# A change to a kernel

A Trainium2 kernel in raw Bass. Each change is traced through the code before it is run; then its result is given, and at the end why.

## The inputs

From the reference program:

~~~python
D_MODEL = 1024
BATCH = 1
SEQ = 256
DEPTH = 2
N_META = 16
GRID_W = 64
BLOCK = 128
FRONT_PAD = BLOCK - N_META
EPS = 1e-6
D_FF = 4 * D_MODEL
A_HEADS = 4
A_DK = 128
A_DV = 128
A_CHUNK = 64
A_CONV = 5
A_QKW = A_HEADS * A_DK
A_VW = A_HEADS * A_DV
B_HEADS = 8
B_KV = 2
B_HD = 64
B_WIN = 128
B_QW = B_HEADS * B_HD
B_KVW = B_KV * B_HD
C_HEADS = 8
C_KV = 2
C_HD = 128
C_QW = C_HEADS * C_HD
C_KVW = C_KV * C_HD
ROPE_THETA = 10000.0
MIX_AB = A_VW + B_QW
AB_SIZES = (A_QKW, A_QKW, A_VW, A_VW, 2 * A_HEADS, 2 * A_HEADS, B_QW, B_KVW, B_KVW)
IN_AB = sum(AB_SIZES)
IN_C = C_QW + 2 * C_KVW
N_MEM = 256
NEG_INF = -1e30
HEAD_DIM = 64
ROPE_DIM = HEAD_DIM // 4
ROPE_THETA_2 = 500000.0
A_HEADS_2 = 8
A_WIDTH = A_HEADS_2 * HEAD_DIM
MOBA_BLOCK = 256
MOBA_TOPK = 3
MOBA_QCHUNK = 32
B_GROUPS = 8
B_WIDTH = B_GROUPS * HEAD_DIM
GMLP_CHUNK = 128
GLA_HEADS = 4
GLA_DK = (D_MODEL // 2) // GLA_HEADS
GLA_DV = D_MODEL // GLA_HEADS
GLA_LOWRANK = 16
GLA_TAU = 16.0
GLA_CHUNK = 64
def setup_inputs(seed=0):
    out = dict(first_inputs(seed))
    for name, value in second_inputs(seed + 1).items():
        if name != "x":
            out[name + "_2"] = value
    return out
def setup_inputs(seed=0):
    import zlib
    import numpy as np
    out = dict(_drawn_inputs(seed))
    spreads = {}
    factors = {'attn_norm_g': 3.498,
     'a_out_norm_g': 5.881,
     'b_q_norm_g': 8.0,
     'b_k_norm_g': 8.0,
     'b_sink': 8.0,
     'c_q_norm_g': 8.0,
     'c_k_norm_g': 8.0,
     'norm_mix_2': 3.08,
     'norm_mem_q_2': 8.0,
     'norm_mem_kv_2': 8.0,
     'norm_ffn_2': 3.991,
     'ev_q_gain_2': 8.0,
     'ev_k_gain_2': 8.0,
     'ev_b_s_2': 8.0,
     'ev_ln_g_2': 8.0,
     'ev_ln_b_2': 8.0,
     'od_b_g_2': 8.0,
     'od_o_gain_2': 7.978,
     'xa_q_gain_2': 8.0,
     'xa_k_gain_2': 8.0}
    for name, (base, spread) in spreads.items():
        noise = np.random.default_rng([zlib.crc32(name.encode()), seed]).standard_normal(out[name].shape)
        drawn = base * np.exp(spread * noise) if base else spread * noise
        out[name] = jnp.asarray(drawn.astype(out[name].dtype))
    for name, factor in factors.items():
        out[name] = (out[name] * factor).astype(out[name].dtype)
    return out
~~~

## The kernel

This version passes the check below. Parts that the changes do not touch are left out, as marked.

~~~python
from contextlib import ExitStack
import numpy as np
import concourse.bass as bass
from concourse import mybir
F32, F32R, I32 = mybir.dt.float32, mybir.dt.float32r, mybir.dt.int32
ALU, ACT, AX = mybir.AluOpType, mybir.ActivationFunctionType, mybir.AxisListType
P = 128
D = 1024
KD = D // P
NMETA, SEQ, GRID_W = 16, 256, 64
T = NMETA + SEQ
REAL = slice(NMETA, T)
TILES = [(0, NMETA), (NMETA, NMETA + P), (NMETA + P, T)]
WINDOW = 128
BLOCK = 512
HALF = BLOCK // 2
# ... lines 17 to 25 left out
TILE = 64
# ... lines 27 to 69 left out
    for level in range(LEVELS):
# ... lines 71 to 86 left out
class Phase:
    def __init__(self, first, blocks, up=None, down=None, token_blocks=(), done=None):
        self.first, self.blocks, self.n, self.up, self.down = first, blocks, len(blocks), up, down
        self.token_blocks, self.done = token_blocks, done
def weight_plan(w):
    phases, at = {}, 0
    def cols(x, c, width=BLOCK, rows=slice(None), into=0):
        return (into, width, x[rows, c:c + width].rearrange("(k p) n -> p k n", p=P))
    def add(name, blocks, **more):
        nonlocal at
        phases[name] = Phase(at, blocks, **more)
        at += len(blocks)
    x = w["w_in_ab"][0]
# ... lines 100 to 106 stand in the diff
        blocks = [[(0, BLOCK, up[0])]]
        for i in range(N_UNITS):
            if i + 1 < N_UNITS:
                blocks.append([(0, BLOCK, up[i + 1])])
            blocks.append([(None, 0, down[i])])
        add(f"mlp{layer}", blocks, up=up, down=down)
    relu_mlp(0)
    x = w["w_qkv_c"][0]
    add("c_kv", [[cols(x, 1024)]], done=(1, 2, 4, 4))
    add("c_q", [[cols(x, c)] for c in (0, BLOCK)])
    add("c_out", [[cols(w["w_out_c"][0], c)] for c in (0, BLOCK)])
    relu_mlp(1)
    def second(layer):
# ... lines 120 to 128 left out
        gu, down = w["ffn_w_gu_2"][layer], w["ffn_w_down_2"][layer]
# ... lines 130 to 149 left out
def program(nc, w, out):
    phases, n_blocks = weight_plan(w)
    (_, C), (_, E) = shape_constants()
    (cw, ew) = (sum(n for _, n in C.values()), sum(n for _, n in E.values()))
    with ExitStack() as ctx:
        def sb(name, shape, dtype=F32):
            return ctx.enter_context(nc.sbuf_tensor(name, shape, dtype))
        def sem(name):
            return ctx.enter_context(nc.semaphore(name))
        raw = sb("raw", [P, 2, KD, BLOCK])
        w_hi = sb("w_hi", [P, 4, KD * P], F32R)
        w_lo = sb("w_lo", [P, 4, KD * P], F32R)
        hidden = sb("hidden", [P, KD, T])
# ... lines 163 to 165 left out
        a_hi, a_lo = sb("a_hi", [P, KD, T], F32R), sb("a_lo", [P, KD, T], F32R)
# ... lines 167 to 178 left out
        tile_bank = [ctx.enter_context(nc.psum_tensor(f"ps{i}", [P, 512], F32)) for i in range(4)]
        score_banks = ctx.enter_context(nc.psum_tensor("ps45", [P, 2, 512], F32))
        b4, b5 = score_banks[:, 0], score_banks[:, 1]
        b6, b7 = (ctx.enter_context(nc.psum_tensor(f"ps{i}", [P, 512], F32)) for i in (6, 7))
# ... lines 183 to 221 left out
        CHAINS = ((2, 1), (1, 0), (1, 1), (2, 0))
        FIRST = ((0, 0), (0, 1))
# ... lines 224 to 258 left out
        gu, gv, gt = area(mx, 7168, 4, SEQ), area(mx, 8192, 2, BLOCK), area(mx, 9216, 2, BLOCK)
# ... lines 260 to 278 left out
        tile_summed, tile_read = sem("tile_summed"), sem("tile_read")
# ... lines 280 to 296 left out
        M = {n: sem(n) for n in (
            "ab_turned ab_turn_read conv_done d_blocks d_copied d_cum d_cum_read d_diff d_dm d_egr d_first d_gate_exp d_gates d_gk d_kdec "
            "d_kn d_kq d_n d_nn d_o1 d_o d_o_read d_qe d_rows d_s d_s_kept d_s_read d_tiles d_turned d_v d_vnew d_w d_w_copied d_wk "
            "d_wk_copied d_x d_x5 d_x6 d_xt d_y d_yt f_ready f_t f_w f_w_copied f_x f_xt f_y "
            "q_meta sink_meta d_sq d_qsum d_rs d_normed g_ln g_mixed g_n g_read g_sq g_stat gelu kv_dup l_att l_attc l_e1 l_exp l_gate l_ks "
            "l_q l_qc l_qx l_off l_offc l_low l_lowc l_w_high l_w_low l_o l_oc l_qk l_scan rope_angle rope_sin silu_done silu_r ws_read "
            "ws_turned ").split()}
        landed_at, tile_at, wide, quarter_done, so_far = [], [0], [], [], [0, 0]
# ... lines 305 to 312 left out
        LOOP_BLOCKS, LOOP_TILES, LOOP_LANDED, LOOP_UNITS = 4, 24, 32, 2
# ... lines 314 to 321 left out
        def quarter(part, b, q):
            return part[:, q].rearrange("p (k n) -> p k n", n=(2 if wide[b] else 1) * P)
# ... lines 324 to 337 left out
        def g_out(c):
            return gt[:, c].rearrange("p (g i) -> p g i", g=4)
# ... lines 340 to 347 left out
        WINDOW_UNITS, AB_BEFORE = 17, 2
# ... lines 349 to 356 stand in the diff
        TOP = 6
        def prepared(chain):
# ... lines 359 to 364 stand in the diff
            s, e = TILES[chain[0]]
            return s, e, e - s
# ... lines 367 to 377 stand in the diff
            at_ = 0
            for c, (s, e) in enumerate(TILES):
                for d in range(2):
                    if (c, d) == chain:
                        return at_, 4 * (e - s)
                    at_ += 4 * (e - s)
        def inverse(chain):
            at_, n = chain_place(chain)
            return inner[:, 2176 + at_:2176 + at_ + n]
        def inner_product(chain):
            at_, n = chain_place(chain)
# ... lines 389 to 394 left out
        def off_blocks(d, b):
            low, high = slice(0, b), slice(b, 2 * b)
            for at_ in range(0, P, 2 * b):
                rows, cols = (low, high) if d == 0 else (high, low)
# ... lines 399 to 415 left out
        def first_of(name):
            return phases[name].first
# ... lines 418 to 465 left out
        def _(pe):
            op = [0]
            def split_ready(b, q, g=None):
                pe.wait_ge(low_split, looped(4 * b + q + 1, 4 * LOOP_BLOCKS, g))
# ... lines 470 to 495 left out
            def tile_t(b, t, x, ts, ready=None, g=None):
                split_ready(b, t, g)
                bank_free(b, t, g)
                transposed_tile(t, x, ts, tile_bank[t], ready).then_inc(tile_summed, 1)
            def block_wide(b, first, chunks, ts, ready, g=None):
                n = ts.stop - ts.start
                for t in range(8):
                    if t % 2 == 0:
                        split_ready(b, t // 2, g)
                    bank_free(b, t, g)
                    cols = slice(t % 2 * P, (t % 2 + 1) * P)
                    hi, lo = quarter(w_hi, b, t // 2), quarter(w_lo, b, t // 2)
                    for k in range(chunks):
                        if t == 0:
                            pe.wait_ge(operand_split, looped(ready + k + 1, 4 * LOOP_UNITS, g))
                        at_k = (first + k) % KD
                        pe.matmul(tile_bank[t % 4][:, 0:n], hi[:, k, cols], a[0][:, at_k, ts], start=k == 0, stop=False)
                        pe.matmul(tile_bank[t % 4][:, 0:n], hi[:, k, cols], a[1][:, at_k, ts], start=False, stop=False)
                        mm = pe.matmul(tile_bank[t % 4][:, 0:n], lo[:, k, cols], a[0][:, at_k, ts], start=False,
                                       stop=k == chunks - 1)
                    mm.then_inc(tile_summed, 1)
# ... lines 517 to 519 left out
            def tile_v(b, t, x, offset):
# ... lines 521 to 523 left out
                at_ = offset + t % 2 * P
                token_tile(t // 2 * 2, 2, P, x, slice(at_, at_ + P), tile_bank[t], 0).then_inc(tile_summed, 1)
# ... lines 526 to 558 left out
            def head_norms(units, swap=None, between=None):
                base, r0 = hn[0], ropes[0]
# ... lines 561 to 579 left out
            def attention(units, following, between=None):
# ... lines 581 to 634 left out
                if following is not None:
                    pe.wait_ge(tile_read, tile_at[first_of(following)])
# ... lines 637 to 679 left out
            def out_product(name, ts, ready):
                for i in range(phases[name].n):
                    block_t(phases[name].first + i, a, ts, ready=ready if i == 0 else None)
# ... lines 683 to 696 left out
            def mlp_swiglu(name, layer, ts):
# ... lines 698 to 707 left out
                block_wide(b, start // P, LAST_ROWS[layer] // P, ts, base + start // P)
                op[0] += D_FF2 // P
            def chunks_ready(n=KD):
                op[0] += n
                return [op[0] - n + k + 1 for k in range(n)]
            def delta_rows(chain):
                c, d = chain
                s, e, n = tokens_of(chain)
                for h, hs in enumerate(heads_of(n)):
# ... lines 717 to 722 stand in the diff
            def delta_queries(chain):
                s, e, n = tokens_of(chain)
                pe.wait_ge(M["d_diff"], prepared(chain))
                pe.wait_ge(M["d_egr"], prepared(chain))
                for h, hs in enumerate(heads_of(n)):
                    mm = pe.matmul(query_bank(chain)[0:n, hs], qkv[:, 4 + h, s:e], qkv[:, h, s:e], start=True, stop=True)
                mm.then_inc(M["d_kq"], 1)
            def delta_first(chain):
                c, d = chain
                s, e, n = tokens_of(chain)
# ... lines 733 to 737 left out
                for h, hs in enumerate(heads_of(n)):
                    mm = pe.matmul(query_bank(chain)[0:n, hs], qkv[:, 4 + h, s:e], qkv[:, h, s:e], start=True, stop=True)
# ... lines 740 to 753 stand in the diff
                    mm.then_inc(M["f_w"], 1)
# ... lines 755 to 761 stand in the diff
                                      start=True, stop=True)
                    for hs in heads_of(NMETA):
                        mm = pe.matmul(first_bank(d, 5)[0:NMETA, hs], wt[0, d][0:NMETA, hs], x[0:NMETA, hs],
                                       start=True, stop=True)
                    mm.then_inc(M["f_y"], 1)
            def chain_w(level, chain):
# ... lines 768 to 774 stand in the diff
                    if level < TOP:
                        for block in tiles():
                            mm = pe.matmul(bank[block, h * TILE:(h + 1) * TILE], nn[chain][block, columns(h, block)],
                                           xt_tiles[chain][block, h], start=True, stop=True)
                    else:
                        (rows, cols), = off_blocks(chain[1], TILE)
                        mm = pe.matmul(bank[cols, h * TILE:(h + 1) * TILE], nn[chain][rows, columns(h, cols)],
                                       xt_tiles[chain][rows, h], start=True, stop=True)
                mm.then_inc(M["d_w"], 1)
# ... lines 784 to 789 stand in the diff
                if level < TOP - 1:
# ... lines 791 to 819 left out
            def key_product(chain):
                n = tokens_of(chain)[2]
                pe.wait_ge(M["d_kn"], KEY_NORMS.index(chain) + 1)
# ... lines 823 to 826 left out
            def state_product(chain, old):
                n = tokens_of(chain)[2]
                pe.wait_ge(M["d_wk_copied"], KEY_NORMS.index(chain) + 1)
# ... lines 830 to 833 left out
            def state_update(chain):
                n = tokens_of(chain)[2]
                pe.wait_ge(M["d_kdec"], KEY_DECAYS.index(chain) + 1)
                pe.wait_ge(M["d_vnew"], VALUES.index(chain) + 1)
# ... lines 838 to 841 left out
            def inner_output(chain, start, stop):
                n = tokens_of(chain)[2]
                pe.wait_ge(M["d_vnew"], VALUES.index(chain) + 1)
# ... lines 845 to 848 left out
            def state_output(chain, old):
# ... lines 850 to 877 stand in the diff
                    for chain in CHAINS:
# ... lines 879 to 1011 left out
            full = slice(0, T)
# ... lines 1013 to 1022 left out
            def kvb_tile(t):
                split_ready(b, t if t < 2 else 3)
                bank_free(b, t)
                transposed_tile(t, u, full, tile_bank[t]).then_inc(tile_summed, 1 if t < 2 else 2)
# ... lines 1027 to 1037 left out
            for m, h in window_units():
                lo, hi = TILES[m]
# ... lines 1040 to 1048 left out
            def window_step(k):
# ... lines 1050 to 1058 left out
                if j in (0, 1):
                    if j == 0:
                        pe.wait_ge(tile_read, tile_at[first_of("ab_out")])
# ... lines 1062 to 1071 left out
            def delta_turn(i, m, source):
# ... lines 1073 to 1076 left out
                for h in range(A_HEADS):
                    mm = pe.transpose(tile_bank[i % 4][0:e - s, h * P:(h + 1) * P], qkv[:, source + h, s:e], ident)
                mm.then_inc(M["d_turned"], 1)
            def delta_decays():
                pe.wait_ge(M["d_gates"], 1)
                for c, (s, e) in enumerate(TILES):
                    n = e - s
                    for d in range(2):
                        mm = pe.matmul(b6[0:n, 8 * c + 4 * d:8 * c + 4 * d + 4], table(("tri_f", "tri_b")[d])[0:n, 0:n],
                                       decay[0:n, c, 4 * d:4 * d + 4], start=True, stop=True)
                mm.then_inc(M["d_cum"], 1)
            attention(units, None, between=window_step)
# ... lines 1089 to 1095 stand in the diff
                for k in range(lo, hi):
                    turn_rows((b4, b5), [(m * P, P, mem_rows[:, m, k * P:k * P + P]) for m in range(2)])
            def query_swap(n):
                pe.wait_ge(tile_read, tile_at[first_of("c_q")] + n + 1)
                if n >= 2:
                    pe.wait_ge(query_turned, n - 1)
                pe.matmul((b6, b7)[n % 2][:, 0:SEQ], turn_gain, qc[:, n], start=True, stop=True).then_inc(query_swapped, 1)
            def head_sum(n):
                query_sum((b5, tile_bank[0])[n // 4], [(2 * (n % 4) + m, [head_sq[:, n % 2, m * P:m * P + P]]) for m in range(2)])
            def key_swap(i):
# ... lines 1106 to 1108 left out
                pe.matmul(b4[:, 0:T], table("swap_pairs"), hn_n[:, i, 0:T], start=True, stop=True).then_inc(hn_swapped, 1)
            def query_step(n):
# ... lines 1111 to 1120 left out
                if n == 7:
                    pe.wait_ge(tile_read, tile_at[first_of("c_q") + 1] + 1)
# ... lines 1123 to 1125 left out
            for t in range(2):
                split_ready(b, t)
                bank_free(b, t)
                transposed_tile(t, u, full, tile_bank[t], ready if t == 0 else None).then_inc(tile_summed, 1)
# ... lines 1130 to 1137 left out
            token_tile(2, 2, P, u, slice(144, 144 + P), tile_bank[2], HALF).then_inc(tile_summed, 1)
            memory_turns(4, 6)
            bank_free(b, 3)
            token_tile(2, 2, P, u, slice(0, P), tile_bank[3], 0).then_inc(tile_summed, 1)
# ... lines 1142 to 1176 left out
            for layer in range(2):
# ... lines 1178 to 1180 left out
                if layer == 0:
# ... lines 1182 to 1186 left out
                    def query_swap(n):
# ... lines 1188 to 1190 left out
                        pe.matmul((b6, b7)[n % 2][:, 0:SEQ], turn_gain, mq[:, n], start=True, stop=True).then_inc(query_swapped, 1)
# ... lines 1192 to 1246 left out
                if layer == 0:
                    pe.wait_ge(hn_ln, hn[0])
                    pe.wait_ge(tile_read, tile_at[first_of("xkv0")])
# ... lines 1250 to 1300 left out
                def last_sums(k):
                    if k == 1:
                        pe.wait_ge(tile_read, tile_at[first_of(f"x_out{layer}")])
# ... lines 1304 to 1312 left out
        def _(act):
# ... lines 1314 to 1319 left out
            def split_high(b, q, g=None):
                if b >= n_blocks:
                    return
                if q == 0:
                    act.wait_ge(raw_in[b % 2], looped(landed_at[b], LOOP_LANDED, g))
                if b >= 1:
                    act.wait_ge(tile_summed, looped(quarter_done[b - 1][q], LOOP_TILES, g))
                act.activation(quarter(w_hi, b, q), raw_quarter(b, q), ACT.Copy).then_inc(high_split, 1)
# ... lines 1328 to 1465 left out
            def pair_result(v):
                m, j = EV_PAIRS[v]
                act.wait_ge(pair_summed, v + 1)
                act.activation(product[0][:, j, 16 + m * P:16 + (m + 1) * P], b7[:, 0:P], ACT.Copy).then_inc(operand_high, 1)
                op[0] += 1
            def residual(name, norm, ts):
                def evac(i, t):
                    finish_chunk(4 * i + t, norm, (tile_read, tile_at[phases[name].first + i] + t + 1), ts)
                stream(name, evac)
            ff = [0]
            def mlp_relu(name, norm, ts):
# ... lines 1477 to 1482 left out
                def down(b, g=None):
                    for q in range(4):
                        split_high(b + 1, q, g)
# ... lines 1486 to 1497 left out
            def closing_down(b, norm, ts):
                for k in range(KD):
                    if norm is not None:
                        finish_chunk(k, norm, (tile_read, tile_at[b] + k + 1), ts)
                    if k % 2 == 1:
                        split_high(b + 1, k // 2)
# ... lines 1504 to 1533 left out
            def first_square(k):
# ... lines 1535 to 1539 left out
                act.activation(squares[:, f % 2], hidden[:, k], ACT.Square).then_inc(squared, 1)
# ... lines 1541 to 1611 left out
            def decays(chain):
                (c, d), n = chain, tokens_of(chain)[2]
                dh = slice(4 * d, 4 * d + 4)
                act.wait_ge(M["d_diff"], prepared(chain))
                act.activation(dm[chain][0:n, 0:4 * n], dm[chain][0:n, 0:4 * n], ACT.Exp).then_inc(M["d_dm"], 1)
                if chain in KEY_DECAYS:
                    ins = act.activation(kdf[0:n, c, dh], d_tmp[0:n, c, dh], ACT.Exp)
                if chain in KEY_DECAYS and chain in QUERY_DECAYS:
                    rows = row_bank(chain)[:, 0:4 * n].rearrange("p (h i) -> p h i", h=4)
                    act.activation(egl[:, c, dh], rows[:, :, last_token(chain)], ACT.Exp)
                if chain in QUERY_DECAYS:
                    ins = act.activation(decayed_queries(c, d), row_bank(chain)[:, 0:4 * n], ACT.Exp)
# ... lines 1624 to 1630 stand in the diff
                for block in tiles():
# ... lines 1632 to 1650 stand in the diff
                    act.wait_ge(M["d_w"], chain_at(level, chain))
                    rows = slice(0, P) if level < TOP else half_of((chain[0], 1 - chain[1]))
                    ins = act.activation(wt[chain][rows, 0:HALF], bank[rows, 0:HALF], ACT.Copy, scale=-1.0)
                    ins.then_inc(M["d_w_copied"], 1)
                if level == TOP - 1:
                    for r, chain in enumerate(CHAINS):
                        act.wait_ge(M["d_y"], r + 1)
                        for rows, cols in off_blocks(chain[1], 32):
                            at_ = cols.start % TILE
                            ins = act.activation(inverse(chain)[rows].rearrange("p (h i) -> p h i", h=4)[:, :, cols],
# ... lines 1661 to 1667 stand in the diff
            act.wait_ge(M["d_o1"], 1)
            act.activation(o_delta[:, :, TILES[1][0]:TILES[1][1]], O_BANKS[1][:].rearrange("p (h i) -> p h i", h=4), ACT.Copy)\
# ... lines 1670 to 1673 left out
            def gated_norms(units, chunk_of, fill=None, first=None):
# ... lines 1675 to 1688 left out
                head_norms(units, between=between, first=first, used=lambda v, i: (hn_gated, g0 + (i - 1) * per))
                if fill is None:
# ... lines 1691 to 1697 stand in the diff
            def memory_square(k):
                f = fin[0]
# ... lines 1700 to 1703 left out
            for q in range(2):
                split_high(phases["c_q"].first, q)
# ... lines 1706 to 1735 left out
            for layer in range(2):
# ... lines 1737 to 1747 left out
                if layer == 0:
# ... lines 1749 to 1778 left out
                    def gate_norm(k):
                        if k == 2:
                            act.wait_ge(M["g_stat"], 1)
                            act.wait_ge(M["ws_turned"], 2)
                            act.activation(gt, gv, ACT.Square).then_inc(M["g_sq"], 1)
# ... lines 1784 to 1887 left out
        def _(dve):
# ... lines 1889 to 1894 left out
            def split_low(b, q, g=None):
                b, q = (b, q) if q >= 0 else (b - 1, 3)
                if b >= n_blocks:
                    return
                dve.wait_ge(high_split, looped(4 * b + q + 1, 4 * LOOP_BLOCKS, g))
                dve.tensor_tensor(quarter(w_lo, b, q), raw_quarter(b, q), quarter(w_hi, b, q).bitcast(F32), ALU.subtract)\
                    .then_inc(low_split, 1)
# ... lines 1902 to 1926 left out
            def scaled(target, t, gt, ts, scale=None):
                dve.wait_ge(tile_summed, gt + 1)
# ... lines 1929 to 1931 left out
            def scaled_tokens(target, t, gt, column):
                dve.wait_ge(tile_summed, gt + 1)
                dve.tensor_scalar(target, tile_bank[t][:, 0:HALF], column, None, ALU.mult).then_inc(tile_read, 1)
            def add_tile(k, t, gt, ts, first=False):
                dve.wait_ge(tile_summed, gt + 1)
                dve.wait_ge(tile_read, gt)
# ... lines 1938 to 1940 left out
            def head_norms(units, rope=None, gate=None, ts=slice(0, T), between=None):
                base, r0, n = hn[0], ropes[0], len(units)
                chunk = [0]
                def scale(i):
# ... lines 1945 to 1947 left out
                    if rope is not None and r0 + i >= 2:
                        dve.wait_ge(hn_swapped, r0 + i - 1)
# ... lines 1950 to 2084 left out
            def residual(name, norm, ts):
                def evac(i, t, gt):
                    add_tile(4 * i + t, t, gt, ts)
                    if 4 * i + t >= 1:
                        finish_low(4 * i + t - 1, norm, ts)
                    if 4 * i + t == KD - 1:
                        finish_low(KD - 1, norm, ts)
                stream(name, evac)
            ff = [0]
            def mlp_relu(name, norm, ts):
# ... lines 2095 to 2100 left out
                def up(b, unit, g=None):
                    for t in range(4):
                        gt, f = looped(tile_at[b] + t, LOOP_TILES, g), f0 + 4 * unit + t
# ... lines 2104 to 2109 left out
                        dve.wait_ge(tile_read, gt + 1)
# ... lines 2111 to 2127 left out
            def down(b, ts, norm=None, g=None):
                for k in range(KD):
                    add_tile(k, k % 4, looped(tile_at[b] + k, LOOP_TILES, g), ts)
                    if norm is not None and k >= 1:
                        finish_low(k - 1, norm, ts)
                    if norm is not None and k == KD - 1:
                        finish_low(k, norm, ts)
                    if k % 2 == 1:
                        split_low(b + 1, k // 2 - 1, g)
            ff_relu = 2 * D_FF // P
            def mlp_swiglu(name, norm, ts):
                b, n = phases[name].first, ts.stop - ts.start
                for i in range(D_FF2 // HALF):
                    for t in range(4):
                        gt = tile_at[b] + t
# ... lines 2143 to 2147 left out
                        if t >= 2:
                            ff[0] += 1
                            dve.wait_ge(operand_split, op[0])
                            dve.wait_ge(tile_read, gt + 1)
# ... lines 2152 to 2164 left out
            dve.tensor_copy(gains[:], b7[:, 0:96]).then_inc(turn_read, 1)
            def first_copy(k):
                dve.tensor_copy(hidden[:, k], chunk_bank(k)[:, 0:T]).then_inc(turn_read, 1)
# ... lines 2168 to 2188 left out
            full = slice(0, T)
# ... lines 2190 to 2205 left out
            def kvb_step(t):
                gt = tile_at[phases["ab_kvb"].first] + t
                if t < 2:
                    scaled((kb, hn_t[:, 0])[t], t, gt, full)
                else:
                    dve.wait_ge(tile_summed, gt + 1)
                    dve.tensor_tensor(hn_t[0:16, 1], tile_bank[2][0:16, 0:T], rs[0:16], ALU.mult).then_inc(tile_read, 2)
# ... lines 2213 to 2225 left out
            dve.tensor_copy(hab[:, 1:3], b7[:, 16:48].rearrange("p (m d) -> p m d", m=2)).then_inc(M["ab_turn_read"], 1)
# ... lines 2227 to 2234 left out
            def conv_step(k):
# ... lines 2236 to 2246 left out
                if k == 1:
                    dve.wait_ge(M["d_cum"], 1)
                    dve.tensor_copy(gcc[0:NMETA, 0], b6[0:NMETA, 0:8])
                    dve.tensor_copy(gcc[:, 1:3], b6[:, 8:24].rearrange("p (c h) -> p c h", c=2)).then_inc(M["d_cum_read"], 1)
# ... lines 2251 to 2266 left out
            def key_columns(chain):
                c, d = chain
                return tokens_of(chain)[2], c, slice(4 * d, 4 * d + 4)
            def differences(chain):
                n, c, dh = key_columns(chain)
                d = chain[1]
# ... lines 2273 to 2279 stand in the diff
                for h, hs in enumerate(heads_of(n)):
                    ins = dve.scalar_tensor_tensor(dm[chain][0:n, hs], rows[:, hs], gcc[0:n, c, 4 * d + h:4 * d + h + 1],
                                                   table(("neg_f", "neg_b")[d])[0:n, 0:n], ALU.subtract, ALU.add)
                ins.then_inc(M["d_diff"], 1)
            def key_products(chain):
                n, c, dh = key_columns(chain)
# ... lines 2286 to 2294 stand in the diff
                ins.then_inc(M["d_nn"], 1)
            def query_products(chain):
                n = tokens_of(chain)[2]
                if chain[0]:
                    dve.wait_ge(M["d_kq"], made(chain))
                dve.tensor_tensor(inner_product(chain)[0:n], query_bank(chain)[0:n, 0:4 * n], dm[chain][0:n, 0:4 * n], ALU.mult)\
                    .then_inc(M["d_n"], 1)
            def level_mask(level, n):
                cols = min(n, TILE)
                return early_table(f"level{level}")[0:n, 0:cols].unsqueeze(1).to_broadcast([n, 4, cols])
            def first_identity(d):
                x, n = inverse((0, d))[0:NMETA], NMETA
                dve.wait_ge(M["d_nn"], prepared((0, d)))
                link(dve.tensor_tensor(by_head(x), by_head(nn[0, d][0:n]), level_mask(0, n), ALU.mult))
                dve.tensor_tensor(by_head(x), ident[0:n, 0:n].unsqueeze(1).to_broadcast([n, 4, n]), by_head(x), ALU.subtract)\
# ... lines 2310 to 2321 stand in the diff
                            .then_inc(M["f_xt"], 1)
                    dve.wait_ge(M["f_x"], 2 * (level - 1) + d + 1)
                    dve.copy_predicated(by_head(inverse((0, d))[0:NMETA]), mask, by_head(first_bank(d, 5)[0:NMETA]))\
                        .then_inc(M["f_x"], 1)
            def turn_identity(chain):
                r = CHAINS.index(chain)
                dve.wait_ge(M["d_tiles"], r + 1)
                dve.wait_ge(M["d_blocks"], r + 1)
# ... lines 2330 to 2362 stand in the diff
                    if level < TOP:
                        dve.wait_ge(M["d_yt"], chain_at(level, chain))
                        dve.wait_ge(M["d_xt"], chain_at(level, chain))
                    if level < TOP - 1:
# ... lines 2367 to 2369 left out
                        if level < TOP - 2:
                            ins = dve.transpose(xt[chain][:, 0:HALF], xt[chain][:, HALF:BLOCK])
# ... lines 2372 to 2375 left out
                    elif level == TOP - 1:
                        rows, cols = list(off_blocks(chain[1], 32))[chain[1]]
                        at_ = slice(rows.start % TILE, rows.start % TILE + 32)
                        dve.tensor_copy(xt_tiles[chain][cols, :, at_], by_head(x_bank[cols, 0:HALF])[:, :, at_])\
                            .then_inc(M["d_xt"], 1)
                    else:
                        (rows, cols), = off_blocks(chain[1], 64)
                        dve.wait_ge(M["d_y"], 4 + r + 1)
                        dve.tensor_copy(by_head(x[rows])[:, :, cols], by_head(x_bank[rows, 0:HALF])).then_inc(M["d_x6"], 1)
            def new_values(chain):
                n, c, dh = key_columns(chain)
                dve.wait_ge(M["d_v"], VALUES.index(chain) + 1)
                dve.tensor_tensor(by_head(v_new[chain][0:n]), by_head(V_BANKS[chain][0:n]),
                                  beta[0:n, c, dh].unsqueeze(2).to_broadcast([n, 4, P]), ALU.mult).then_inc(M["d_vnew"], 1)
# ... lines 2390 to 2397 stand in the diff
                dve.wait_ge(M["d_s"], 3 + d)
# ... lines 2399 to 2405 left out
                dve.tensor_copy(o_delta[:, :, s:e], by_head(O_BANKS[c][:, 0:4 * (e - s)])).then_inc(M["d_o_read"], 1)
# ... lines 2407 to 2413 stand in the diff
                for i in range(4):
                    dve.wait_ge(turned, first_turn + i + 1)
                    dve.tensor_copy(out_rows[:, i // 2, i % 2 * BLOCK:(i % 2 + 1) * BLOCK],
                                    tile_bank[(first_turn + i) % 4][:]).then_inc(turn_read, 1)
            def memory_chunks(lo, hi):
                for k in range(lo, hi):
                    dve.wait_ge(turned, 11 + k)
                    dve.tensor_copy(memory[:, k], (b4, b5)[(10 + k) % 2][:, 0:SEQ]).then_inc(turn_read, 1)
# ... lines 2422 to 2433 left out
            dve.wait_ge(tile_summed, tile_at[kv] + 3)
# ... lines 2435 to 2437 left out
            dve.wait_ge(tile_summed, tile_at[kv] + 4)
            dve.tensor_scalar(vc[:, 0], tile_bank[3][:, 0:HALF], rs_tok[:, 0:1], None, ALU.mult).then_inc(tile_read, 1)
# ... lines 2440 to 2489 left out
            for layer in range(2):
# ... lines 2491 to 2497 left out
                def project_memory(i, t, gt):
                    if i < 2:
                        scaled(xk[:, 4 * i + t], t, gt, slice(0, SEQ), rs_mem)
                    else:
                        at_ = (i - 2) * BLOCK + t // 2 * HALF
# ... lines 2503 to 2632 left out
                else:
                    def project_od(i, t, gt):
                        if i == 1 and t == 0:
                            turn_rs(rs_tok[:, 0:2], 2)
                        if i in (2, 3):
                            at_ = (i - 2) * BLOCK + t // 2 * HALF
# ... lines 2639 to 2742 left out
        def _(pool):
# ... lines 2744 to 2790 left out
            def decay_queries(chain):
                s, e, n = tokens_of(chain)
                q = by_head(decayed_queries(*chain))
                pool.wait_ge(M["d_egr"], prepared(chain))
                pool.tensor_tensor(q, q, qkv[:, 0:4, s:e], ALU.mult).then_inc(M["d_qe"], 1)
            def weigh_keys(target, chain, weights, done):
                (c, d), n = chain, tokens_of(chain)[2]
                pool.wait_ge(M["d_egr"], prepared(chain))
# ... lines 2799 to 2858 left out
~~~

## The check

Each version is built for the chip and then run in the instruction-level simulator with its race detector on. The run must end, and the outputs must be finite and agree with the reference within bounds. A version can fail by a data race, a semaphore race, a deadlock, NaN or inf, wrong values, a read of memory that it has not written, or a refusal by the build. The simulator fills memory that was never written with NaN and refuses most reads of bytes that still belong to an earlier tile. The race detector takes semaphore waits and drains, with what follows from them, as order. Queue order serves between TensorE's matmuls and transposes, except in the row-tile case below; on another engine it does not order a compute instruction's write after an earlier compute instruction's read, whatever the distance. It also counts as data races, when nothing orders them, two engines on one PSUM bank and 32-partition quadrant, reads included; two matmuls from different row tiles of one tiling mode into one bank and quadrant; and two Pool instructions in which different Q7 cores both read or both write the same 16 partitions, the cores being counted from each operand's start partition. A wait on an engine's compute instruction covers its earlier compute instructions. Most reads of SBUF or PSUM bytes last written under another tensor's name are refused, padding included.

## Change 1, to the kernel above

~~~diff
--- before.py
+++ after.py
@@ -100,7 +100,8 @@
     add("ab_qb", [[cols(x, 2064)]])
     add("ab_kvb", [[cols(x, 2576, 256), cols(x, 2048, 128, into=256)]])
     add("ab_qkvz", [[cols(x, c)] for c in range(0, 2048, BLOCK)])
-    add("ab_out", [[cols(w["w_out_ab"][0], c)] for c in (0, BLOCK)])
+    x = w["w_out_ab"][0]
+    add("ab_out", [[(None, 0, x[rows:rows + BLOCK].rearrange("(k p) n -> p k n", p=P))] for rows in (BLOCK, 0)])
     def relu_mlp(layer):
         up = w["w_ff1"][layer].rearrange("(k p) (g n) -> g p k n", p=P, n=UNIT)
         down = w["w_ff2"][layer].rearrange("(g k p) n -> g p k n", p=P, k=UNIT // P)
@@ -349,8 +350,9 @@
         CONV_DVE = (2, 5, 8, 11)
         conv_part = area(mx, 9952, 2, T)
         delta_sq, delta_r = area(work, 0, 4, T), area(work, 4 * T, 4, T)
-        PREPARED = FIRST + CHAINS
-        CHAIN_BANKS = dict(zip(CHAINS, ((tile_bank[0], tile_bank[1]), (tile_bank[2], tile_bank[3]), (b4, b5), (b6, b7))))
+        PREPARED = CHAINS[0:1] + FIRST + CHAINS[1:]
+        CHAIN_BANKS = dict(zip(CHAINS, ((tile_bank[0], tile_bank[1]), (tile_bank[2], tile_bank[3]), (b4, b6), (b5, b7))))
+        KEY_BANKS = {2: tile_bank[1], 1: tile_bank[3]}
         KEY_DECAYS, QUERY_DECAYS = ((0, 0), (2, 1), (1, 0), (1, 1)), ((0, 1), (1, 0), (1, 1), (2, 0))
         KEY_NORMS = ((1, 0), (1, 1), (2, 0), (0, 1))
         VALUES = ((0, 0), (2, 1), (1, 0), (1, 1), (2, 0), (0, 1))
@@ -359,6 +361,8 @@
             return PREPARED.index(chain) + 1
         def made(chain):
             return CHAINS.index(chain) + 1
+        def products_order(chain):
+            return FIRST.index(chain) + 1 if chain in FIRST else CHAINS.index(chain) + 3
         def chain_at(level, chain):
             return 4 * (level - 1) + CHAINS.index(chain) + 1
         def tokens_of(chain):
@@ -367,11 +371,12 @@
         def heads_of(n):
             return [slice(h * n, (h + 1) * n) for h in range(A_HEADS)]
         def first_bank(d, what):
-            return (b6, b7)[d][:, 64 * what:64 * what + 64]
+            at_ = 64 * (3 * d + what % 3)
+            return b7[:, at_:at_ + 64]
         def row_bank(chain):
             return first_bank(chain[1], 0) if chain[0] == 0 else CHAIN_BANKS[chain][0][:]
         def key_bank(chain):
-            return first_bank(chain[1], 1) if chain[0] == 0 else CHAIN_BANKS[chain][1][:]
+            return first_bank(chain[1], 1) if chain[0] == 0 else KEY_BANKS[chain[0]][:]
         def query_bank(chain):
             return first_bank(chain[1], 2) if chain[0] == 0 else CHAIN_BANKS[chain][0][:]
         def chain_place(chain):
@@ -717,6 +722,8 @@
                     g = decay[0:n, c, 4 * d + h:4 * d + h + 1].to_broadcast([n, P])
                     mm = pe.matmul(row_bank(chain)[:, hs], g, table(("tri_f", "tri_b")[d])[0:n, 0:n], start=True, stop=True)
                 mm.then_inc(M["d_rows"], 1)
+            def delta_keys(chain):
+                s, e, n = tokens_of(chain)
                 for h, hs in enumerate(heads_of(n)):
                     mm = pe.matmul(key_bank(chain)[0:n, hs], qkv[:, 4 + h, s:e], qkv[:, 4 + h, s:e], start=True, stop=True)
                 mm.then_inc(M["d_gk"], 1)
@@ -740,14 +747,14 @@
                 mm.then_inc(M["f_ready"], 1)
             def first_turn():
                 for d in range(2):
-                    pe.wait_ge(M["f_x"], d + 1)
+                    pe.wait_ge(M["f_x"], 2)
                     for hs in heads_of(NMETA):
                         mm = pe.transpose(first_bank(d, 3)[0:NMETA, hs], inverse((0, d))[0:NMETA, hs], ident[0:NMETA, 0:NMETA])
                     mm.then_inc(M["f_t"], 1)
             def first_w(level):
                 for d in range(2):
-                    pe.wait_ge(M["f_xt"], 2 * (level - 1) + d + 1)
-                    pe.wait_ge(M["f_x"], 2 * (level - 1) + d + 1)
+                    pe.wait_ge(M["f_xt"], 2 * level)
+                    pe.wait_ge(M["f_x"], 2 * level)
                     for hs in heads_of(NMETA):
                         mm = pe.matmul(first_bank(d, 3)[0:NMETA, hs], nn[0, d][0:NMETA, hs], xt[0, d][0:NMETA, hs],
                                        start=True, stop=True)
@@ -755,7 +762,7 @@
             def first_x(level):
                 for d in range(2):
                     x = inverse((0, d))
-                    pe.wait_ge(M["f_w_copied"], 2 * (level - 1) + d + 1)
+                    pe.wait_ge(M["f_w_copied"], 2 * level)
                     if level < 3:
                         for hs in heads_of(NMETA):
                             pe.matmul(first_bank(d, 4)[0:NMETA, hs], x[0:NMETA, hs], wt[0, d][0:NMETA, hs],
@@ -768,7 +775,7 @@
                 bank = CHAIN_BANKS[chain][0]
                 pe.wait_ge(M["d_xt"], chain_at(level, chain))
                 if level == 1:
-                    pe.wait_ge(M["d_n"], prepared(chain))
+                    pe.wait_ge(M["d_n"], products_order(chain))
                 if level == TOP:
                     pe.wait_ge(M["d_x5"], CHAINS.index(chain) + 1)
                 for h in range(A_HEADS):
@@ -784,6 +791,12 @@
             def chain_x(level, chain):
                 w_bank, x_bank = CHAIN_BANKS[chain]
                 x, w = inverse(chain), wt[chain]
+                if level == 1:
+                    pe.wait_ge(M["d_nn"], len(PREPARED))
+                    if chain == CHAINS[2]:
+                        pe.wait_ge(tile_read, tile_at[first_of("ab_out")] + 8)
+                    if chain == CHAINS[3]:
+                        pe.wait_ge(M["f_x"], 8)
                 pe.wait_ge(M["d_w_copied"], chain_at(level, chain))
                 if level < TOP:
                     pe.wait_ge(M["d_x"], chain_at(level, chain))
@@ -850,28 +863,49 @@
                 pe.wait_ge(M["d_qe"], QUERY_DECAYS.index(chain) + 1)
                 for h, hs in enumerate(heads_of(tokens_of(chain)[2])):
                     pe.matmul(O_BANKS[chain[0]][:, hs], old(h), decayed_queries(*chain)[:, hs], start=False, stop=False)
+            def window_part(t):
+                b = first_of("ab_out")
+                if t % 2 == 0:
+                    split_ready(b, t // 2)
+                pe.wait_ge(tile_read, tile_at[b] + t)
+                cols = slice(t % 2 * P, (t % 2 + 1) * P)
+                hi, lo = quarter(w_hi, b, t // 2), quarter(w_lo, b, t // 2)
+                for k in range(4):
+                    pe.matmul(b6[:, 0:T], hi[:, k, cols], a_hi[:, 4 + k], start=k == 0, stop=False)
+                    pe.matmul(b6[:, 0:T], hi[:, k, cols], a_lo[:, 4 + k], start=False, stop=False)
+                    mm = pe.matmul(b6[:, 0:T], lo[:, k, cols], a_hi[:, 4 + k], start=False, stop=k == 3)
+                mm.then_inc(tile_summed, 1)
             def gated_delta():
                 pe.wait_ge(M["d_copied"], 6)
+                r0, r1, r2, r3 = CHAINS
+                delta_rows(r0)
+                delta_keys(r0)
                 pe.wait_ge(operand_split, window_ready)
-                r0, r1, r2, r3 = CHAINS
                 for chain in FIRST:
                     delta_first(chain)
-                delta_rows(r0)
                 delta_rows(r1)
+                delta_keys(r1)
+                delta_rows(r2)
+                delta_rows(r3)
+                window_part(0)
+                delta_queries(r0)
+                window_part(1)
                 first_turn()
-                delta_queries(r0)
+                window_part(2)
+                delta_queries(r1)
                 first_w(1)
-                delta_rows(r2)
+                window_part(3)
                 first_x(1)
-                delta_queries(r1)
+                delta_queries(r2)
+                window_part(4)
                 first_w(2)
+                window_part(5)
                 first_x(2)
-                delta_queries(r2)
+                delta_queries(r3)
+                window_part(6)
                 first_w(3)
+                window_part(7)
                 first_x(3)
-                pe.wait_ge(M["f_x"], 8)
-                delta_rows(r3)
-                delta_queries(r3)
                 for level in range(1, TOP + 1):
                     for chain in CHAINS:
                         chain_w(level, chain)
@@ -1089,7 +1123,8 @@
             window_ready = op[0]
             gated_delta()
             head_norms([(1, T, ones)] * 4)
-            out_product("ab_out", full, chunks_ready(4) + [window_ready] * 4)
+            op[0] += 4
+            block_wide(first_of("ab_out") + 1, 0, 4, full, op[0] - 4)
             mlp_relu("mlp0", full)
             ready = chunks_ready()
             def memory_turns(lo, hi):
@@ -1624,7 +1659,7 @@
                 ins.then_inc(M["d_egr"], 1)
             def first_copy(level):
                 for d in range(2):
-                    act.wait_ge(M["f_w"], 2 * (level - 1) + d + 1)
+                    act.wait_ge(M["f_w"], 2 * level)
                     act.activation(wt[0, d][0:NMETA], first_bank(d, 3)[0:NMETA], ACT.Copy, scale=-1.0).then_inc(M["f_w_copied"], 1)
             def gather_blocks(chain):
                 act.wait_ge(M["d_nn"], prepared(chain))
@@ -1632,19 +1667,20 @@
                     ins = act.activation(xt_tiles[chain][block], nn[chain][block].rearrange("p (h i) -> p h i", h=4)[:, :, block],
                                          ACT.Copy, scale=-1.0)
                 ins.then_inc(M["d_blocks"], 1)
+            r0, r1, r2, r3 = CHAINS
+            decays(r0)
             for chain in FIRST:
                 decays(chain)
-            decays(CHAINS[0])
-            gather_blocks(CHAINS[0])
-            decays(CHAINS[1])
-            gather_blocks(CHAINS[1])
+            decays(r1)
+            gather_blocks(r0)
+            decays(r2)
+            gather_blocks(r1)
             first_copy(1)
-            decays(CHAINS[2])
+            decays(r3)
+            gather_blocks(r2)
             first_copy(2)
-            gather_blocks(CHAINS[2])
+            gather_blocks(r3)
             first_copy(3)
-            decays(CHAINS[3])
-            gather_blocks(CHAINS[3])
             for level in range(1, TOP + 1):
                 for chain in CHAINS:
                     bank = CHAIN_BANKS[chain][0]
@@ -1661,7 +1697,12 @@
                                                  CHAIN_BANKS[chain][0][rows, 0:HALF].rearrange("p (h i) -> p h i", h=4)
                                                  [:, :, at_:at_ + 32], ACT.Copy)
                         ins.then_inc(M["d_x5"], 1)
+            out_block = phases["ab_out"].first
+            for q in range(3):
+                split_high(out_block + 1, q)
             for i, chain in enumerate(KEY_NORMS):
+                if i == 2:
+                    split_high(out_block + 1, 3)
                 n = 4 * tokens_of(chain)[2]
                 act.wait_ge(M["d_wk"], i + 1)
                 act.activation(wk[chain][:, 0:n], WK_BANKS[chain][:, 0:n], ACT.Copy, scale=-1.0).then_inc(M["d_wk_copied"], 1)
@@ -1691,7 +1732,7 @@
                     high(len(units) - 1)
             gated, gts = [0], slice(0, T)
             gated_norms([(o_delta[:, h], T, 1.0 / P, T, (M["d_o_read"], 3)) for h in range(4)], range(4))
-            residual("ab_out", "mlp0", slice(0, T))
+            closing_down(out_block + 1, "mlp0", slice(0, T))
             norm_rs(rs, T)
             mlp_relu("mlp0", "attn1", slice(0, T))
             norm_rs(rs, T)
@@ -2273,7 +2314,7 @@
                 if c:
                     dve.wait_ge(M["d_rows"], made(chain))
                 else:
-                    dve.wait_ge(M["f_ready"], d + 1)
+                    dve.wait_ge(M["f_ready"], 2)
                 rows = row_bank(chain)[0:n, 0:4 * n]
                 if chain in KEY_DECAYS:
                     dve.tensor_tensor(d_tmp[0:n, c, dh], by_head(rows)[:, :, last_token(chain)], gcc[0:n, c, dh], ALU.subtract)
@@ -2286,9 +2327,9 @@
                 d = chain[1]
                 dve.wait_ge(M["d_dm"], prepared(chain))
                 if c:
-                    dve.wait_ge(M["d_gk"], made(chain))
+                    dve.wait_ge(M["d_gk"], 1 if chain[0] == 2 else 2)
                 else:
-                    dve.wait_ge(M["d_egr"], prepared(chain))
+                    dve.wait_ge(M["d_egr"], prepared(FIRST[1]))
                 for h, hs in enumerate(heads_of(n)):
                     ins = dve.scalar_tensor_tensor(nn[chain][0:n, hs], key_bank(chain)[0:n, hs],
                                                    beta[0:n, c, 4 * d + h:4 * d + h + 1], dm[chain][0:n, hs], ALU.mult, ALU.mult)
@@ -2310,12 +2351,12 @@
                     .then_inc(M["f_x"], 1)
             def first_turned():
                 for d in range(2):
-                    dve.wait_ge(M["f_t"], d + 1)
+                    dve.wait_ge(M["f_t"], 2)
                     dve.tensor_copy(xt[0, d][0:NMETA], first_bank(d, 3)[0:NMETA]).then_inc(M["f_xt"], 1)
             def first_level(level):
                 mask = level_mask(level, NMETA).bitcast(I32)
                 for d in range(2):
-                    dve.wait_ge(M["f_y"], 2 * (level - 1) + d + 1)
+                    dve.wait_ge(M["f_y"], 2 * level)
                     if level < 3:
                         dve.wait_ge(M["f_xt"], 2 * (level - 1) + d + 1)
                         dve.copy_predicated(by_head(xt[0, d][0:NMETA]), mask, by_head(first_bank(d, 4)[0:NMETA]))\
@@ -2330,33 +2371,48 @@
                 dve.copy_predicated(x_tiles[chain], level_mask(0, P).bitcast(I32), xt_tiles[chain]).then_inc(M["d_x"], 1)
                 dve.wait_ge(M["d_x"], r + 1)
                 dve.transpose(xt[chain][:, HALF:BLOCK], xt[chain][:, 0:HALF]).then_inc(M["d_xt"], 1)
+            out_block = phases["ab_out"].first
+            def add_part(k):
+                gt = tile_at[out_block] + k
+                dve.wait_ge(tile_summed, gt + 1)
+                dve.wait_ge(tile_read, gt)
+                dve.tensor_tensor(hidden[:, k], b6[:, 0:T], hidden[:, k], ALU.add).then_inc(tile_read, 1)
             r0, r1, r2, r3 = CHAINS
+            differences(r0)
             for chain in FIRST:
                 differences(chain)
+            differences(r1)
+            add_part(0)
+            key_products(r0)
             for chain in FIRST:
                 key_products(chain)
                 query_products(chain)
                 first_identity(chain[1])
-            differences(r0)
-            key_products(r0)
+            add_part(1)
+            differences(r2)
+            split_low(out_block, 3)
+            query_products(r0)
+            turn_identity(r0)
             first_turned()
-            differences(r1)
-            query_products(r0)
+            add_part(2)
             key_products(r1)
+            differences(r3)
+            query_products(r1)
+            turn_identity(r1)
+            add_part(3)
             first_level(1)
-            turn_identity(r0)
-            differences(r2)
-            query_products(r1)
+            key_products(r2)
+            query_products(r2)
+            turn_identity(r2)
+            add_part(4)
+            key_products(r3)
+            add_part(5)
             first_level(2)
-            key_products(r2)
-            turn_identity(r1)
-            first_level(3)
-            differences(r3)
-            query_products(r2)
-            key_products(r3)
-            turn_identity(r2)
             query_products(r3)
             turn_identity(r3)
+            add_part(6)
+            add_part(7)
+            first_level(3)
             for level in range(1, TOP + 1):
                 for r, chain in enumerate(CHAINS):
                     x, x_bank = inverse(chain), CHAIN_BANKS[chain][1]
@@ -2390,8 +2446,10 @@
             new_values((0, 0))
             new_values((2, 1))
             for d in range(2):
+                split_low(out_block + 1, d)
                 dve.wait_ge(M["d_s"], d + 1)
                 dve.tensor_copy(state[:, d], by_head(S_BANKS[d][:])).then_inc(M["d_s_read"], 1)
+            split_low(out_block + 1, 2)
             new_values((1, 0))
             new_values((1, 1))
             for d in range(2):
@@ -2407,7 +2465,7 @@
             dve.wait_ge(M["silu_r"], 1)
             head_norms([([o_delta[:, h]], [col("a_out")], [o_delta[:, h]]) for h in range(4)],
                        gate=[za[:, h] for h in range(4)], ts=full)
-            residual("ab_out", "mlp0", full)
+            down(out_block + 1, full, "mlp0")
             rms_ready()
             mlp_relu("mlp0", "attn1", full)
             def closing(first_turn):
~~~

### Trace

1. The hunks in order.
- `ab_out` becomes two row blocks, rows 512..1023 and then 0..511, each [128, 4, 1024] in the `None` (wide) form.
- `PREPARED` becomes r0, F0, F1, r1, r2, r3. r2 owns (b4, b6) and r3 owns (b5, b7). `KEY_BANKS` holds tb1 and tb3. `products_order` is new.
- `first_bank` packs both meta chains into b7, columns 0..383.
- `delta_keys` is split from `delta_rows`; the f_x, f_xt and f_w_copied waits change.
- `chain_w` and `chain_x` get new level 1 waits.
- `window_part` is added on b6 and the PE prologue is reordered; `block_wide` does the second block.
- ACT: f_w waits, prologue order, `split_high`, `closing_down`.
- DVE: f_ready, d_gk, d_egr, f_t and f_y waits, `add_part`, order, `split_low`, `down`.

2. Do the blocks carry the right weights? `down[i]` of the MLP has the same "p k n" shape, with k=4 and n=1024. A wide quarter is [128, 4, 256]. `window_part(t)` takes quarter t//2 and column half t%2, so t=0 covers output columns 0..127 and t=7 covers 896..1023. Block 0 holds rows 512..1023 and pairs with `a_hi[:, 4 + k]`. Block 1 pairs with first=0, chunks=4. All 1024 rows are used once. The lines computing `wide`, `quarter_done` and `landed_at` are left out.

3. Do the counts on reordered semaphores still name the right chain? DVE runs `differences` as r0, F0, F1, r1, r2, r3, giving d_diff 1..6. ACT runs `decays` in that order, giving d_dm and d_egr 1..6. DVE runs `key_products` likewise, giving d_nn 1..6. All equal `PREPARED`. `query_products` runs F0, F1, r0..r3, so d_n is 1..6; `products_order(r0)`=3 and r3 gives 6. d_rows runs r0..r3, as does d_kq. These agree.

4. Shared key banks: tb1 is written by `delta_keys(r0)` for tokens 144..271 and read for r0 and r3, both chunk 2. tb3 serves r1 and r2. The products depend on the chunk alone. d_gk is 1 after r0 and 2 after r1, matching `1 if chain[0] == 2 else 2`. Does `chain_x(1, r0)` overwrite tb1 before r3 reads it? It waits d_nn >= 6, which includes r3.

5. Bank b7 holds both meta chains, so every handover must cover both. The PSUM page of the Trainium skill makes any two engines on one bank and quadrant a collision, reads included.
- DVE's first read waits `f_ready` 2.
- ACT reads b7 only for (0,1), which is in `QUERY_DECAYS`, after d_diff 3. DVE then reads tb2, b6 and tb1, and returns to b7 only after d_egr 3.
- `first_turn` waits f_x 2, after all four product reads.
- DVE copies after f_t 2; `first_w(1)` waits f_xt 2; ACT copies after f_w 2; `first_x(1)` waits f_w_copied 2; DVE waits f_y 2.
- Level 2 uses 4 throughout and level 3 uses 6. The final f_x is 8, which `chain_x(1, r3)` awaits.
Slots: 3%3=0, 4%3=1, 5%3=2, each 64 columns; d=1 ends at 384. The matmuls are single start/stop products, so cleared written-bits in neighbouring columns change no sum.

6. Bank b6: `window_part(t)` waits tile_read >= base+t, so add t-1 has finished. `add_part(t)` waits tile_summed base+t+1. The accumulation has start at k=0 only and no other group uses b6 meanwhile. Its first write follows `operand_split >= window_ready`, the point at which the old meta chain also wrote b6. `chain_x(1, r2)` waits base+8. T=272 fits in 512.

7. Other banks: `delta_queries(r0)` overwrites the rows in tb0 after d_diff 1 and d_egr 1. r1 uses 4, r2 uses 5 (ACT reads b4) and r3 uses 6 (ACT reads b5). `chain_w` level 1 then waits d_n. Before `operand_split` PE now writes tb0 and tb1; `d_copied` 6 covers the turns there. DVE writes dm[r0] only after d_rows 1, and that wait covers PE's earlier attention matmuls.

8. Is there a wait cycle?
- DVE reaches `add_part(0)` after d_rows 2, and PE has issued part 0 by then. Then f_x 2 needs d_egr 3, which ACT gives. PE passes `first_turn`.
- DVE `turn_identity(r0)` needs gather r0, after decays r1 (d_diff 4, already given).
- `add_part(2)` needs part 2, which waits on add 1, already done. `key_products(r1)` gives d_nn 4, ACT gathers r1 and does `first_copy(1)`, which frees `first_x(1)`.
- `add_part(3)` precedes `first_level(1)`, and part 3 precedes `first_x(1)`.
- `query_products(r2)` needs queries r2 after `first_x(1)`: available. Part 4 follows.
- Part 5 needs only `first_w(2)` (f_xt 4, f_x 4 given) and add 4.
- Queries r3 follow `first_x(2)`; part 6 needs low quarter 3, supplied by `split_low(out_block, 3)` earlier.
- Part 7 needs `first_w(3)`, satisfied by f_x 6; `first_level(3)` comes last.
No cycle appears. Pool's order is left out; its printed waits are on d_egr, all supplied.

9. Weight splitting: quarter 3 low of the first block is issued once. For the next block, ACT issues high 0, 1, 2 after the levels and 3 at i == 2. DVE issues low 0, 1, 2; `down` at k=1 calls `split_low(b + 1, -1)`, which is quarter 3 of this block, before PE needs it at t=6. The last call, at k=7, is quarter 2 of the following block, the usual MLP lag. Overwriting w_hi waits for `quarter_done`, and w_lo follows through high_split.

10. Residual: `hidden` gets eight window adds, then eight delta adds; `add_tile` waits tile_read gt, covering the earlier add. `finish_chunk(k)` waits tile_at+k+1 of the second block. `op[0] += 4` replaces `chunks_ready(4)`, and ready+k+1 names the four gated heads.

11. After the levels, which bank is freed by which wait? Old b6 was r3's w bank, drained by ACT before `chain_x(TOP, r3)`. Now it is r2's x bank, drained at d_x6 3. The assignment of V, WK, S and O banks and their waits are left out, so this cannot be followed further. b5 moves the other way, to a w bank drained before the loop ends.

12. Forecast: the riskiest new access is the packed b7, closed by f_ready 2, d_egr 3 and the 2*level waits; b6 is closed by the tile_read and tile_summed ladder. The remaining doubt is b6 after the levels, in unprinted lines. The printed code points to a pass.

Verdict before the run: it passes the check (chance of passing: 74 in 100).

### Result

The version passed the check.

## Why change 1 passed

A near version failed with a data race:

~~~text
PsumBankConflict: PSUM bank conflict (core 0): DVE READ(ps7) and the earlier PE WRITE(ps7) both use PSUM bank 7, partitions 0-31, and nothing orders them: the earlier instruction is PE instruction #781 and engine DVE is only synchronized with PE instructions through #777.
Prior Instruction I-1321 :  PE Matmult out=[dt.float32@ps7_set+240:[[512, 128], [1, 16]]] in=[dt.float32@cst_set+768:[[1963, 16], [1, 16]], dt.float32@small_set+95:[[768, 16], [0, 128]]] start_tensor_calc=True stop_tensor_calc=True tile_size=(32, 128) tile_position=(0, 0) 
[cut]
~~~

From that version to this one:

~~~diff
--- before.py
+++ after.py
@@ -748,5 +748,5 @@
             def first_turn():
                 for d in range(2):
-                    pe.wait_ge(M["f_x"], d + 1)
+                    pe.wait_ge(M["f_x"], 2)
                     for hs in heads_of(NMETA):
                         mm = pe.transpose(first_bank(d, 3)[0:NMETA, hs], inverse((0, d))[0:NMETA, hs], ident[0:NMETA, 0:NMETA])
@@ -754,6 +754,6 @@
             def first_w(level):
                 for d in range(2):
-                    pe.wait_ge(M["f_xt"], 2 * (level - 1) + d + 1)
-                    pe.wait_ge(M["f_x"], 2 * (level - 1) + d + 1)
+                    pe.wait_ge(M["f_xt"], 2 * level)
+                    pe.wait_ge(M["f_x"], 2 * level)
                     for hs in heads_of(NMETA):
                         mm = pe.matmul(first_bank(d, 3)[0:NMETA, hs], nn[0, d][0:NMETA, hs], xt[0, d][0:NMETA, hs],
@@ -763,5 +763,5 @@
                 for d in range(2):
                     x = inverse((0, d))
-                    pe.wait_ge(M["f_w_copied"], 2 * (level - 1) + d + 1)
+                    pe.wait_ge(M["f_w_copied"], 2 * level)
                     if level < 3:
                         for hs in heads_of(NMETA):
@@ -1660,5 +1660,5 @@
             def first_copy(level):
                 for d in range(2):
-                    act.wait_ge(M["f_w"], 2 * (level - 1) + d + 1)
+                    act.wait_ge(M["f_w"], 2 * level)
                     act.activation(wt[0, d][0:NMETA], first_bank(d, 3)[0:NMETA], ACT.Copy, scale=-1.0).then_inc(M["f_w_copied"], 1)
             def gather_blocks(chain):
@@ -2315,5 +2315,5 @@
                     dve.wait_ge(M["d_rows"], made(chain))
                 else:
-                    dve.wait_ge(M["f_ready"], d + 1)
+                    dve.wait_ge(M["f_ready"], 2)
                 rows = row_bank(chain)[0:n, 0:4 * n]
                 if chain in KEY_DECAYS:
@@ -2330,5 +2330,5 @@
                     dve.wait_ge(M["d_gk"], 1 if chain[0] == 2 else 2)
                 else:
-                    dve.wait_ge(M["d_egr"], prepared(chain))
+                    dve.wait_ge(M["d_egr"], prepared(FIRST[1]))
                 for h, hs in enumerate(heads_of(n)):
                     ins = dve.scalar_tensor_tensor(nn[chain][0:n, hs], key_bank(chain)[0:n, hs],
@@ -2352,10 +2352,10 @@
             def first_turned():
                 for d in range(2):
-                    dve.wait_ge(M["f_t"], d + 1)
+                    dve.wait_ge(M["f_t"], 2)
                     dve.tensor_copy(xt[0, d][0:NMETA], first_bank(d, 3)[0:NMETA]).then_inc(M["f_xt"], 1)
             def first_level(level):
                 mask = level_mask(level, NMETA).bitcast(I32)
                 for d in range(2):
-                    dve.wait_ge(M["f_y"], 2 * (level - 1) + d + 1)
+                    dve.wait_ge(M["f_y"], 2 * level)
                     if level < 3:
                         dve.wait_ge(M["f_xt"], 2 * (level - 1) + d + 1)
~~~

Packing `first_bank` for both meta chains into `b7` is the likeliest place to break. `delta_first` for (0, 1) still writes that bank after the increment for (0, 0). The wait `dve.wait_ge(M["f_ready"], 2)` keeps DVE's first read behind both.

The near version waited `d + 1`, which is 1 for (0, 0). Its message fits. The PE write is at `ps7_set+240`, and `first_bank(1, 0)` starts at 64 * 3 = 192, so head 3 with 16 columns starts at 240. That is the last row matmul of (0, 1), the fourth after #777, namely #781. The message does not print the DVE read, but it fits `differences((0, 0))`: in the near version that call waits only for `f_ready` 1, while `differences((0, 1))` already waits for 2, which covers #781. The columns are disjoint, but bank and partitions 0-31 are shared.

The deciding rule is the check's statement, also the PSUM page's: two engines on one bank and quadrant conflict, reads included. The old kernel was protected by `(b6, b7)[d]`, one bank per direction.

The `2 * level` waits on f_w, f_y, f_xt, f_x and f_w_copied, with f_x 2, f_t 2 and `prepared(FIRST[1])` = 3, close the later handovers. What each would do alone was not run.

On a chip. No chip run of this version is shown, and a pass in the simulator leaves that open.

The trace in hindsight. The forecast was right. Step 5 decided it: it named the packed `b7`, the bank and quadrant rule and each handover wait, with f_ready 2 first. One remark in step 8 is too strong: d_rows 2 does not show that PE has issued part 0, since `delta_keys(r1)`, `delta_rows(r2)` and `delta_rows(r3)` still stand before `window_part(0)`; `add_part(0)` waits on tile_summed for it, and the printed code shows no wait cycle there. Recounted: d_diff and d_egr 3 for F1, f_x 2 + 3 * 2 = 8, slot end 384, d_nn 6, `products_order(r3)` 6. The result settles, for the checker, step 11's doubt about `b6` after the levels, step 8's open Pool order, and step 2's unprinted `wide`, `quarter_done` and `landed_at`. Step 7's remark that `d_copied` 6 covers the turns in tb0 and tb1 rested on left-out lines, as did step 9's trust in `quarter_done`.

To carry over. When two chains that had a PSUM bank each are packed into one, check that every engine handover waits for both chains' accesses, since disjoint columns of one bank and quadrant still conflict.
